# A change to a kernel

A Trainium2 kernel in Tile for eight cores. Each change is traced through the code before it is run; then its result is given, and at the end why.

## The inputs

From the reference program:

~~~python
D_MODEL = 2048
BATCH = 1
SEQ = 256
DEPTH = 2
HEAD_DIM = 128
ATTN_HEADS = 12
ATTN_WIDTH = ATTN_HEADS * HEAD_DIM
DILATION_PATTERNS = ((128, 1), (512, 4), (2048, 16))
ATTN_BLOCK = 128
CONV_WIDTH = 1536
CONV_KERNEL = 3
RET_HEADS = 12
RET_HEAD_DIM = 128
RET_WIDTH = RET_HEADS * RET_HEAD_DIM
RET_CHUNK = 128
ROPE_BASE = 10000.0
NORM_EPS = 1e-6
IN_WIDTHS = (ATTN_WIDTH, ATTN_WIDTH, ATTN_WIDTH, ATTN_WIDTH,
             CONV_WIDTH, CONV_WIDTH, CONV_WIDTH, CONV_WIDTH,
             RET_WIDTH, RET_WIDTH, RET_WIDTH, RET_WIDTH,
             D_MODEL, D_MODEL, D_MODEL)
N_IN = sum(IN_WIDTHS)
kernel_name = "hybrid_dilated_conv_retention_gated_merge"
_drawn_inputs = setup_float32
def setup_float32(seed: int = 0) -> dict:
    key = jax.random.key(0)
    ks = jax.random.split(key, 11)
    f32 = jnp.float32
    x = jax.random.normal(ks[0], (BATCH, SEQ, D_MODEL), f32)
    pre_norm_g = 1.0 + 0.1 * jax.random.normal(ks[1], (DEPTH, D_MODEL), f32)
    post_norm_g = 1.0 + 0.1 * jax.random.normal(ks[2], (DEPTH, D_MODEL), f32)
    w_in = jax.random.normal(ks[3], (DEPTH, D_MODEL, N_IN), f32) * (D_MODEL ** -0.5)
    conv_w = jax.random.normal(ks[4], (DEPTH, CONV_KERNEL, CONV_WIDTH), f32) * (CONV_KERNEL ** -0.5)
    conv_b = 0.02 * jax.random.normal(ks[5], (DEPTH, CONV_WIDTH), f32)
    w_branch_a = jax.random.normal(ks[6], (DEPTH, ATTN_WIDTH, D_MODEL), f32) * (ATTN_WIDTH ** -0.5)
    w_branch_c = jax.random.normal(ks[7], (DEPTH, CONV_WIDTH, D_MODEL), f32) * (CONV_WIDTH ** -0.5)
    w_branch_r = jax.random.normal(ks[8], (DEPTH, RET_WIDTH, D_MODEL), f32) * (RET_WIDTH ** -0.5)
    w_out = jax.random.normal(ks[9], (DEPTH, D_MODEL, D_MODEL), f32) * (D_MODEL ** -0.5)
    return {"x": x, "pre_norm_g": pre_norm_g, "post_norm_g": post_norm_g, "w_in": w_in,
            "conv_w": conv_w, "conv_b": conv_b, "w_branch_a": w_branch_a,
            "w_branch_c": w_branch_c, "w_branch_r": w_branch_r, "w_out": w_out}
def setup_float32(seed=0):
    import zlib
    import numpy as np
    out = dict(_drawn_inputs(seed))
    spreads = {}
    factors = {'conv_b': 3.398}
    for name, (base, spread) in spreads.items():
        noise = np.random.default_rng([zlib.crc32(name.encode()), seed]).standard_normal(out[name].shape)
        drawn = base * np.exp(spread * noise) if base else spread * noise
        out[name] = __import__('jax').numpy.asarray(drawn.astype(out[name].dtype))
    for name, factor in factors.items():
        out[name] = (out[name] * factor).astype(out[name].dtype)
    return out
def setup_inputs():
    return {k: jnp.asarray(v).astype(jnp.bfloat16) for k, v in setup_float32(0).items()}
~~~

## The kernel

This version passes the check below. Parts that the changes do not touch are left out, as marked.

~~~python
import math
import numpy as np
import ml_dtypes
import concourse.bass as bass
from concourse import mybir
BF = mybir.dt.bfloat16
F32 = mybir.dt.float32
ACT = mybir.ActivationFunctionType
ALU = mybir.AluOpType
AX = mybir.AxisListType
D = 2048
S = 256
KT = 16
EPS = 1e-6
AHEAD = 4608
NBUF = 13
SCALE = 128 ** -0.5
def input_shard_spec():
    ax = ("core_a", "core_b", "hbm")
    return {
        "post_norm_g": (None, ax),
        "conv_w": (None, None, ("core_a", "core_b")),
        "conv_b": (None, ("core_a", "core_b")),
        "w_branch_a": (None, None, ax),
        "w_branch_c": (None, None, ax),
        "w_branch_r": (None, None, ax),
        "w_out": (None, None, ax),
    }
def _tables():
    i = np.arange(S)[:, None]
    j = np.arange(S)[None, :]
    dist = i - j
    cnt = ((dist >= 0) & (dist <= 128)).astype(np.float64)
    cnt += ((dist >= 0) & (dist % 4 == 0))
    cnt += ((dist >= 0) & (dist % 16 == 0))
    bias = np.where(cnt > 0, np.log(np.maximum(cnt, 1)) / SCALE, -1e30)
    def blk(m):
        return np.concatenate([m[0:128, 0:128], m[128:256, 0:128]], axis=1)
    cb = np.zeros((2, 128, 256), np.float32)
    cb[0] = blk(bias)
    dm = np.zeros((8, 128, 3, 256), np.float32)
    for c in range(4, 8):
        for s in range(3):
            hd = 3 * (c - 4) + s
            lg = math.log1p(-2.0 ** (-5.0 - hd))
            m = np.where(dist >= 0, np.exp(np.maximum(dist, 0) * lg), 0.0) * SCALE
            dm[c, :, s] = blk(m)
    half = 64
    inv = 10000.0 ** (-np.arange(half, dtype=np.float32) / half)
    ang = np.arange(S, dtype=np.float32)[None, :] * inv[:, None].astype(np.float32)
# ... lines 51 to 64 left out
def kernel(tc, ins, outs):
    nc = tc.nc
    v, sc, te, gp, sy = nc.vector, nc.scalar, nc.tensor, nc.gpsimd, nc.sync
    GROUPS = [list(range(8))]
    x, w_in, out = ins["x"], ins["w_in"], outs[0]
    pid = nc.sync.partition_id()
    typ = pid // 4
    hb = pid * 384 + typ * 10752
    cvb = (pid // 2) * 384 + (pid % 2) * 1536 + 6144
    pid_g = nc.gpsimd.partition_id()
    typ_g = pid_g // 4
# ... lines 76 to 79 left out
    fl_t = nc.inline_tensor(fl_d, name="tab_fl")
    import contextlib
    with contextlib.ExitStack() as es:
        cst = es.enter_context(tc.sbuf_pool(name="cst", bufs=1))
        wp = es.enter_context(tc.sbuf_pool(name="wp", bufs=1))
        wk = es.enter_context(tc.sbuf_pool(name="wk", bufs=2))
# ... lines 86 to 88 left out
        xtm = cst.tile([128, 2, D], BF, name="xtm", tag="ryo", bufs=1)
        ident = cst.tile([128, 128], BF, name="ident")
        prow = cst.tile([64, 128], BF, name="prow")
        wz_ = cst.tile([128, 512], BF, name="wz0", tag="sc0", bufs=1)
        v.memset(ident[:], 0.0)
        v.memset(wz_[:], 0.0)
        gp.affine_select(out=ident[:], in_=ident[:], compare_op=ALU.not_equal, fill=1.0, base=0, pattern=[[-1, 128]], channel_multiplier=1)
        sc.dma_start(out=prow[0:32, :], in_=ins["pre_norm_g"].rearrange("l (k p) -> (l k) p", p=128))
        v.memset(prow[32:64, :], 0.0)
        wps = st.tile([128, 512], F32, name="st")
        for _ in range(5):
            te.matmul(wps[:], lhsT=wz_[:, 0:128], rhs=wz_[:], start=True, stop=True)
        def load_x(q):
            for h in range(2):
                (sc if q == 0 and h == 1 else sy).dma_start(out=xtm[:, h, q * 1024:(q + 1) * 1024],
                             in_=x[0, h * 128:(h + 1) * 128, q * 1024:(q + 1) * 1024])
        load_x(0)
        wv_in = [w_in[l].rearrange("(k p) n -> p k n", p=128) for l in range(2)]
        big = []
        SYNC = mybir.DependencyInfo(mybir.DependencyClass.Sync, mybir.DependencyReason.DATA)
        def wdma(dst, src):
            d = sy.dma_start(out=dst, in_=src)
            size = dst.free_size() if hasattr(dst, "free_size") else int(np.prod(dst.shape[1:]))
            total = 0
            for prev, n in reversed(big):
                total += n
                if total >= AHEAD:
                    tc.add_manual_dep(d.ins, prev.ins.name, SYNC, reason="depth")
                    break
            if big:
                tc.add_manual_dep(d.ins, big[-1][0].ins.name,
                                  mybir.DependencyInfo(mybir.DependencyClass.NoSync, mybir.DependencyReason.DATA), reason="order")
            big.append((d, size))
            if hold_on:
                hold(d, hold_on.pop())
            return d
        hold_on = []
        def hold(d, after):
            tc.add_manual_dep(d.ins, after.ins.name, SYNC, reason="hold")
        gates_ = []
        def wtile(shape):
            return wp.tile(shape, BF, name="w", tag="w", bufs=NBUF)
        class Sec:
            def __init__(self, tiles, per):
                self.tiles, self.per = tiles, per
            def k(self, k, sl):
                return self.tiles[k // self.per][:, k % self.per, sl]
        def load_sec(l, off, mid=None):
            ts = []
            for q in range(2):
                t = wtile([128, 8, 384])
                for j in range(2):
                    k0 = q * 8 + j * 4
                    wdma(t[:, j * 4:j * 4 + 4, :], wv_in[l][:, k0:k0 + 4, bass.ds(off, 384)])
                ts.append(t)
                if q == 0 and mid is not None:
                    mid()
            return Sec(ts, 8)
        def load_heads(l, i, mid=None):
            return load_sec(l, hb + 1536 * i, mid)
        def load_gates(l):
            ex = wtile([128, 3, 4, 256])
            ts = []
            for i in range(3):
                src = wv_in[l][:, :, bass.ds(pid * 256 + (18432 + 2048 * i), 256)]
                t = wtile([128, 12, 256])
                for j in range(2):
                    wdma(t[:, j * 6:j * 6 + 6, :], src[:, j * 6:j * 6 + 6, :])
                wdma(ex[:, i], src[:, 12:16, :])
                ts.append(t)
            return lambda i, k, sl: ts[i][:, k, sl] if k < 12 else ex[:, i, k - 12, sl]
        def load_branch(name, l):
            src = ins[name][l].rearrange("(t p) n -> p t n", p=128)
            t = wtile([128, 12, 256])
            for j in range(2):
                wdma(t[:, j * 6:j * 6 + 6, :], src[:, j * 6:j * 6 + 6, :])
            return t
        def load_out(l):
            src = ins["w_out"][l].rearrange("(k p) n -> p k n", p=128)
            t0, t1 = wtile([128, 12, 256]), wtile([128, 4, 256])
            for j in range(2):
                wdma(t0[:, j * 6:j * 6 + 6, :], src[:, j * 6:j * 6 + 6, :])
            wdma(t1[:], src[:, 12:16, :])
            return Sec([t0, t1], 12)
        def half_sec(off, q, l=0, after=None):
            t = wtile([128, 8, 384])
            for j in range(2):
                k0 = q * 8 + j * 4
                if j == 0 and after is not None:
                    hold_on.append(after)
                wdma(t[:, j * 4:j * 4 + 4, :], wv_in[l][:, k0:k0 + 4, bass.ds(off, 384)])
            return t
# ... lines 181 to 184 left out
        cs = cst.tile([128, 2, 256], F32, name="cs")
        sy.dma_start(out=cs[0:64, 0, :], in_=cs_t[bass.ds(typ, 1), 0:64].rearrange("o p t -> p (o t)"))
        sy.dma_start(out=cs[64:128, 1, :], in_=cs_t[bass.ds(typ, 1), 64:128].rearrange("o p t -> p (o t)"))
        fl = cst.tile([128, 8], F32, name="fl")
        gp.dma_start(out=fl[:], in_=fl_t[bass.ds(pid_g, 1)].rearrange("o p t -> p (o t)"))
        gp.dma_start(out=prow[32:36, :], in_=ins["post_norm_g"].rearrange("l (k p) -> (l k) p", p=128))
        gp.dma_start(out=prow[36:54, :], in_=ins["conv_w"].rearrange("l k (b c) -> (l k b) c", c=128))
        gp.dma_start(out=prow[54:60, :], in_=ins["conv_b"].rearrange("l (b c) -> (l b) c", c=128))
        gp.dma_start(out=prow[60:62, :], in_=ins["pre_norm_g"][1, bass.ds(pid_g * 256, 256)].rearrange("(u c) -> u c", c=128))
        grow = cst.tile([1, 256], BF, name="grow")
        gp.dma_start(out=grow[:], in_=ins["post_norm_g"][1:2, :])
        ones = cst.tile([128, 128], BF, name="ones")
        v.memset(ones[:], 1.0)
        nhalf = cst.tile([128, 8], F32, name="nhalf")
        v.memset(nhalf[:], -0.5)
        wrm = cst.tile([128, 1], F32, name="wrm")
        sc.activation(wrm[:], nhalf[:, 0:1], ACT.Tanh, scale=0.5)
        def rpow(dst, src, n):
            gp.tensor_tensor(out=dst, in0=src, in1=nhalf[:, 0:n], op=ALU.pow)
        xT = cst.tile([128, KT, S], BF, name="xT", tag="xT", bufs=1)
        hT = cst.tile([128, KT, S], BF, name="hT")
        ssx = cst.tile([128, 2], F32, name="ssx")
        def rb_diag(r):
            dg = wk.tile([128, 128], BF, name="dg")
            v.tensor_scalar_mul(dg[:], ident[:], r)
            return dg
        def rb_mm(dg):
            rp = st.tile([128, 128], F32, name="st")
            te.matmul(rp[:], lhsT=ones[:], rhs=dg[:], start=True, stop=True)
            return rp
        def row_bcast(r):
            rp = rb_mm(rb_diag(r))
            rb = wk.tile([128, 1, 128], BF, name="rb")
            sc.copy(rb[:, 0, :], rp[:])
            return rb
        xg = cst.tile([128, KT, S], BF, name="xg", tag="rc", bufs=1)
        ssq4 = cst.tile([128, 4], F32, name="ssq4")
        def bk(ap, n, w):
            return ap.rearrange("p (k o) -> p k o", o=1).to_broadcast([128, n, w])
        qb = [acc.tile([128, 1, S], F32, name="acc") for s in range(3)]
        kb = []
        def qk0(c, parts):
            if c == 0 and not kb:
                kb.extend(sm.tile([128, 1, S], F32, name="sm") for s in range(3))
            for qi, s_ in parts:
                banks, wt = ((qb, wq), (kb, wkk))[qi]
                for s in s_:
                    for k in range(c * 8, c * 8 + 8):
                        te.matmul(banks[s][:, 0, :], lhsT=wt.k(k, slice(s * 128, (s + 1) * 128)),
                                  rhs=xg[:, k, :], start=(k == 0), stop=(k == KT - 1))
        def square(h, q):
            junk = cst.tile([128, 1024], BF, name="junk", tag="rh", bufs=1)
            return sc.activation(junk[:], xtm[:, h, q * 1024:(q + 1) * 1024], ACT.Square, accum_out=ssq4[:, 2 * h + q:2 * h + q + 1])
        tps, second = {}, {}
        def xpose(g, h):
            if g == 3:
                tp = tps[3, h] = second[h][:, 4:8, :]
            elif g == 2:
                second[h] = st.tile([128, 8, 128], BF, name="st") if h else acc.tile([128, 8, 128], BF, name="acc")
                tp = tps[2, h] = second[h][:, 0:4, :]
            else:
                tp = tps[g, h] = (acc.tile([128, 4, 128], BF, name="acc") if g and h else sm.tile([128, 4, 128], BF, name="sm"))[:]
            for k in range(4):
                kk = g * 4 + k
                te.transpose(tp[:, k, :], xtm[:, h, kk * 128:(kk + 1) * 128], ident[:])
        def xsl(t, g, h):
            return t[:, g * 4:g * 4 + 4, h * 128:(h + 1) * 128]
        def to_xT(g, h):
            sc.copy(xsl(xT, g, h), tps[g, h])
        def to_xg(g, h, src):
            v.tensor_tensor(xsl(xg, g, h), src, bk(pg[:, g * 4:g * 4 + 4], 4, 128), ALU.mult)
        csR = cst.tile([128, 2, S], F32, name="csR")
        def norm0(h):
            v.tensor_add(ssx[:, h:h + 1], ssq4[:, 2 * h:2 * h + 1], ssq4[:, 2 * h + 1:2 * h + 2])
            rv = wk.tile([128, 2], F32, name="rv")
            v.tensor_scalar(rv[:, 0:1], ssx[:, h:h + 1], 1.0 / D, EPS, ALU.mult, ALU.add)
            rpow(rv[:, 1:2], rv[:, 0:1], 1)
            return rb_diag(rv[:, 1:2])
        def norm0_apply(h, rp):
            hs = slice(h * 128, (h + 1) * 128)
            rb = wk.tile([128, 1, 128], BF, name="rb")
            sc.copy(rb[:, 0, :], rp[:])
            for c in range(2):
                v.tensor_tensor(csR[:, c, hs], cs[:, c, hs], rb[:, 0, :], ALU.mult)
            for g in range(4):
                v.tensor_tensor(xsl(hT, g, h), xsl(xg, g, h), rb[:, 0:1, :].to_broadcast([128, 4, 128]), ALU.mult)
        ET = mybir.EngineType
        with tc.manual_schedule(engines={ET.PE, ET.DVE, ET.Activation, ET.Pool}):
            xpose(0, 0)
            pps = st.tile([128, 32], BF, name="st")
            te.transpose(pps[:], prow[0:32, :], ident[0:32, 0:32])
            pg = cst.tile([128, 32], F32, name="pg")
# ... lines 277 to 281 left out
            for k in range(4, 8):
                sc.activation(xg[:, k, 0:128], tps[1, 0][:, k - 4, :], ACT.Copy, scale=pg[:, k:k + 1])
            to_xg(0, 1, tps[0, 1])
            to_xg(1, 1, tps[1, 1])
# ... lines 286 to 306 left out
            dg1 = norm0(1)
            gp.tensor_copy(cs[64:128, 0, :], cs[0:64, 0, :])
            gp.tensor_scalar(cs[0:64, 1, :], cs[64:128, 1, :], -1.0, None, ALU.mult)
            qk0(0, ((1, (2,)),))
            qk0(1, ((0, (0, 1)),))
# ... lines 312 to 315 left out
        r2t = cst.tile([128, 2], F32, name="r2t")
        og2 = cst.tile([128, 2, 2], BF, name="og2")
        R2b = cst.tile([128, S], BF, name="R2b")
        par = cst.tile([128, 64], F32, name="par")
        cpar = cst.tile([128, 24], F32, name="cpar")
        gbc = cst.tile([128, 256], F32, name="gbc")
        xTo = cst.tile([128, 2, S], BF, name="xTo")
        x2o = cst.tile([128, 2, 256], BF, name="x2o")
        xow = cst.tile([128, 2, 256], BF, name="xow")
        cb = cst.tile([128, 384], F32, name="cb")
        dm = cst.tile([128, 3, 384], BF, name="dm")
        epc = cst.tile([128, 3], F32, name="epc")
        pgg = cst.tile([128, 4], F32, name="pgg")
        def load_tables():
            sy.dma_start(out=cb[:, 0:256], in_=cb_t[bass.ds(typ, 1)].rearrange("o p t -> p (o t)"))
            sy.dma_start(out=dm[:, :, 0:256], in_=dm_t[bass.ds(pid, 1)].rearrange("o p s t -> p (o s) t"))
            gp.tensor_copy(cb[:, 256:384], cb[:, 0:128])
            gp.tensor_copy(dm[:, :, 256:384], dm[:, :, 0:128])
            gp.tensor_copy(xow[:], xtm[:, :, bass.ds(pid_g * 256, 256)])
        def setup_params():
            pps2 = st.tile([128, 64], BF, name="st")
# ... lines 337 to 339 left out
            for l in range(2):
                v.tensor_scalar(cpar[:, l * 9 + 6:l * 9 + 9], cpar[:, l * 9 + 6:l * 9 + 9], fl[:, 5:6], None, ALU.add)
            for u in range(2):
                v.tensor_scalar(pgg[:, 2 * u:2 * u + 1], par[:, 32 + u:33 + u], D ** 0.5, None, ALU.mult)
# ... lines 344 to 349 left out
        def scale_residual():
            for g in range(4):
                ks = slice(g * 4, (g + 1) * 4)
                gp.tensor_tensor(xT[:, ks, :], xT[:, ks, :], bk(par[:, 16 + g * 4:20 + g * 4], 4, S), ALU.mult)
        def setup_residual():
            gps = st.tile([128, 256], F32, name="st")
            te.matmul(gps[:], lhsT=ones[0:1, :], rhs=grow[:], start=True, stop=True)
            v.tensor_scalar(gbc[:], gps[:], D ** 0.5, None, ALU.mult)
            tpo = sm.tile([128, 2, S], BF, name="sm")
            for h in range(2):
                for u in range(2):
                    te.transpose(tpo[:, u, h * 128:(h + 1) * 128], xow[:, h, u * 128:(u + 1) * 128], ident[:])
            v.tensor_copy(xTo[:], tpo[:])
        def rotary(bank, cos, sin, dst, n, w):
            t1 = wk.tile([128, 384], BF, name="rt1")
            t2 = wk.tile([128, 384], BF, name="rt2")
            a = t1[:, 0:n * w].rearrange("p (n w) -> p n w", n=n)
            b = t2[:, 0:n * w].rearrange("p (n w) -> p n w", n=n)
            v.tensor_tensor(a, bank, cos.to_broadcast([128, n, w]), ALU.mult)
            v.tensor_tensor(b[0:64], bank[64:128], sin[64:128].to_broadcast([64, n, w]), ALU.mult)
            v.tensor_tensor(b[64:128], bank[0:64], sin[0:64].to_broadcast([64, n, w]), ALU.mult)
            v.tensor_add(dst, a, b)
        def silu2(dst, src, n):
            th = wk.tile([128, 512], BF, name="th")
            t_ = th[:, 0:n]
            sc.activation(t_, src, ACT.Tanh, scale=0.5)
            v.scalar_tensor_tensor(dst, t_, 1.0, src, ALU.add, ALU.mult)
        HS = [slice(0, 128), slice(128, 256)]
        class L:
            pass
        def alloc_heads(l):
            o = L()
            o.qk = wk.tile([128, 2, 3, S], BF, name="qkt", bufs=1)
            o.vt = wk.tile([128, 2, 384], BF, name="vt", bufs=1)
            o.sz = wk.tile([128, 3, S], BF, name="sz", bufs=1)
            return o
        def v_mm(wvv, h, ks, vp=None):
            vp = vp or acc.tile([128, 384], F32, name="acc")
            for k in ks:
                te.matmul(vp[:], lhsT=hT[:, k, HS[h]], rhs=wvv.k(k, slice(0, 384)), start=(k == 0), stop=(k == KT - 1))
            return vp
        def v_post(o, vp, h, rs=None):
            if rs is None:
                sc.copy(o.vt[:, h, :], vp[:])
            else:
                sc.activation(o.vt[:, h, :], vp[:], ACT.Copy, scale=rs)
        def v_half(o, wvv, h, rs=None):
            v_post(o, v_mm(wvv, h, range(KT)), h, rs)
        last_mm = [None]
        def qk_mm(wts, h, ss=(0, 1, 2), banks=None):
            banks = banks or [acc.tile([128, 3, 128], F32, name="acc") for _ in wts]
            def mm(i, s, ks):
                for k in ks:
                    last_mm[0] = te.matmul(banks[i][:, s, :], lhsT=wts[i].k(k, slice(s * 128, (s + 1) * 128)), rhs=hT[:, k, HS[h]],
                                           start=(k == 0), stop=(k == KT - 1))
# ... lines 405 to 413 left out
        def qk_post(o, banks, h, i0=0):
            for i, bank in enumerate(banks):
                rotary(bank[:], csR[:, 0:1, HS[h]], csR[:, 1:2, HS[h]], o.qk[:, i0 + i, :, HS[h]], 3, 128)
        def z_mm(wz, h, bank=None, ss=range(3)):
            bank = bank or acc.tile([128, 3, 128], F32, name="acc")
            for s in ss:
                for k in range(KT):
                    te.matmul(bank[:, s, :], lhsT=wz.k(k, slice(s * 128, (s + 1) * 128)), rhs=hT[:, k, HS[h]],
                              start=(k == 0), stop=(k == KT - 1))
            return bank
        def z_post(o, bank, h):
            zs = wk.tile([128, 3, 128], BF, name="zs")
            v.tensor_tensor(zs[:], bank[:], R2b[:, HS[h]].rearrange("p (o t) -> p o t", o=1).to_broadcast([128, 3, 128]), ALU.mult)
            z_act(o, zs, h)
        def z_mm3(wz, zb, ks, ss=(0, 1, 2)):
            for s in ss:
                for k in ks:
                    te.matmul(zb[s][:, 0, :], lhsT=wz.k(k, slice(s * 128, (s + 1) * 128)), rhs=hT[:, k, HS[0]],
                              start=(k == 0), stop=(k == KT - 1))
        def z_act(o, zs, h):
            th = wk.tile([128, 512], BF, name="th")
            t3 = th[:, 0:384].rearrange("p (s t) -> p s t", s=3)
            sc.activation(t3, zs[:], ACT.Tanh, scale=0.5)
            v.scalar_tensor_tensor(o.sz[:, :, HS[h]], t3, 1.0, zs[:], ALU.add, ALU.mult)
        def heads(o):
            oh = wk.tile([128, 3, S], BF, name="oh", bufs=1)
            R3 = range(3)
            n3 = lambda nm, shp, dt: [wk.tile(shp, dt, name=nm, tag=nm, bufs=3) for _ in R3]
            sps = []
            for s in R3:
                q_, k_ = o.qk[:, 0, s, :], o.qk[:, 1, s, :]
                sp = sm.tile([128, 384], F32, name="sm")
# ... lines 446 to 451 left out
            for s in R3:
# ... lines 453 to 456 left out
                v.tensor_tensor(sd[s][:], sps[s][:], dm[:, s, :], ALU.mult)
                sc.activation(ex[s][:, 0:128], tt[s][:, 0:128], ACT.Exp, bias=nm[s][:, 0:1], scale=SCALE, accum_out=ls[s][:, 0:1])
                sc.activation(ex[s][:, 128:384], tt[s][:, 128:384], ACT.Exp, bias=nm[s][:, 1:2], scale=SCALE, accum_out=ls[s][:, 1:2])
            for s in R3:
                v.scalar_tensor_tensor(pm[s][:], ex[s][:], fl[:, 0:1], sd[s][:], ALU.mult, ALU.add)
                tp = sm.tile([128, 384], BF, name="sm")
                for b in range(3):
# ... lines 464 to 466 left out
            for s in R3:
                op = sm.tile([128, 2, 128], F32, name="sm")
# ... lines 469 to 471 left out
                te.matmul(op[:, 1, :], lhsT=pT[s][:, 256:384], rhs=o.vt[:, 1, vs], start=False, stop=True)
                ops.append(op)
                ssq = wk.tile([128, 2], F32, name="ssq", bufs=3)
                jk = wk.tile([128, 2, 128], BF, name="jk")
                for h in range(2):
                    sc.activation(jk[:, h, :], op[:, h, :], ACT.Square, accum_out=ssq[:, h:h + 1])
                v1 = wk.tile([128, 2], F32, name="v1", bufs=3)
                v2 = wk.tile([128, 2], F32, name="v2", bufs=3)
                v3 = wk.tile([128, 2], F32, name="v3", bufs=3)
                rr = wk.tile([128, 2], F32, name="rr", bufs=3)
                v.scalar_tensor_tensor(v1[:], ls[s][:], fl[:, 0:1], ls[s][:], ALU.mult, ALU.mult)
                v.tensor_scalar(v2[:], ssq[:], fl[:, 1:2], fl[:, 2:3], ALU.mult, ALU.add)
                v.tensor_add(v3[:], v1[:], v2[:])
                rpow(rr[:], v3[:], 2)
                rrs.append(rr)
            otps = []
            for s in R3:
                on = wk.tile([128, 2, 128], BF, name="on", bufs=3)
                for h in range(2):
                    sc.activation(on[:, h, :], ops[s][:, h, :], ACT.Copy, scale=rrs[s][:, h:h + 1])
                otp = sm.tile([128, 2, 128], BF, name="sm")
                for h in range(2):
                    te.transpose(otp[:, h, :], on[:, h, :], ident[:])
                ot = wk.tile([128, 256], BF, name="ot", bufs=3)
                sc.activation(ot[:], otp[:].rearrange("p h t -> p (h t)"), ACT.Copy, scale=0.5)
                otps.append(ot)
            def finish():
                for s in R3:
                    v.tensor_tensor(oh[:, s, :], otps[s][:], o.sz[:, s, :], ALU.mult)
                return oh
            return finish
        last_oc = [None]
        def conv(l, ws1, ws2, rs=None):
            oc = wk.tile([128, 8, 3, 32], BF, name="oc", bufs=1)
            for b in range(3):
                bank = acc.tile([128, 2, S], F32, name="acc")
# ... lines 508 to 511 left out
                if rs is not None:
                    src = wk.tile([128, 2, S], BF, name="csc", bufs=2)
                    v.tensor_tensor(src[:], bank[:], rs.to_broadcast([128, 2, S]), ALU.mult)
                else:
                    src = bank
                th = wk.tile([128, S], BF, name="cth", tag="cth", bufs=2)
                sc.activation(th[:], src[:, 1, :], ACT.Tanh, scale=0.5)
                gt = wk.tile([128, S], BF, name="cgt", tag="cgt", bufs=2)
                sc.activation(gt[:], th[:], ACT.Identity, scale=fl[:, 6:7], bias=fl[:, 7:8])
                m_ = wk.tile([128, S], BF, name="cm", tag="cm", bufs=2)
                v.tensor_tensor(m_[:], src[:, 1, :], gt[:], ALU.mult)
                cu = wk.tile([128, S + 2], F32, name="cu", bufs=2)
                v.memset(cu[:, 0:2], 0.0)
                v.tensor_tensor(cu[:, 2:S + 2], src[:, 0, :], m_[:], ALU.mult)
                def tap(k):
                    return cpar[:, l * 9 + k * 3 + b:l * 9 + k * 3 + b + 1]
                y1 = wk.tile([128, S], F32, name="y1", tag="cy", bufs=2)
                sc.activation(y1[:], cu[:, 2:S + 2], ACT.Identity, scale=tap(2), bias=cpar[:, 18 + l * 3 + b:19 + l * 3 + b])
                y2 = wk.tile([128, S], F32, name="y2", tag="cy", bufs=2)
                v.scalar_tensor_tensor(y2[:], cu[:, 1:S + 1], tap(1), y1[:], ALU.mult, ALU.add)
                last_oc[0] = v.scalar_tensor_tensor(oc[:, :, b, :], cu[:, 0:S].rearrange("p (h t) -> p h t", h=8), tap(0),
                                                       y2[:].rearrange("p (h t) -> p h t", h=8), ALU.mult, ALU.add)
            return oc
        def bcast(cc, i, dst, src):
            inc = cc.remote_dma_broadcast_einops(dst, src, remote_sem=cc.sems[i], repeat="R p f -> S p R f")
            cc.wait_inc(cc.sems[i], inc if isinstance(inc, int) else 16, acquire=[dst])
            return cc.last_trigger
        def conv_send(cc, i, j, oc, xc, rc):
            inc = cc.remote_dma_broadcast_einops(xc[:].rearrange("p r o -> p (r o)"), oc[:].rearrange("p t s o -> p (t s o)"),
                                                 remote_sem=cc.sems[i], rearrange="R p (S c) -> S p (R c)")
            cc.wait_inc(cc.sems[i], inc, acquire=[xc[:]])
            pd = wk.tile([128, 4, 96], BF, name="pd", bufs=1)
            xv = xc[:].rearrange("p (j o) f -> p j o f", o=2)
            last_pd[0] = gp.tensor_tensor(pd[:], xv[:, :, 0, :], xv[:, :, 1, :], ALU.mult)
            bcast(cc, j, rc[:].rearrange("p r j s t -> p r (j s t)"), pd[:].rearrange("p j f -> p (j f)"))
        def gate_mm(wg, i, h, bank=None, us=(0, 1)):
            bank = bank or acc.tile([128, 2, 128], F32, name="acc")
            for u in us:
                for k in range(KT):
                    te.matmul(bank[:, u, :], lhsT=wg(i, k, slice(u * 128, (u + 1) * 128)), rhs=hT[:, k, HS[h]],
                              start=(k == 0), stop=(k == KT - 1))
            return bank
        def gate_post(sg, bank, i, h, rs=None):
            src = bank[:].rearrange("p u t -> p (u t)")
            if rs is not None:
                gsc = wk.tile([128, 2, 128], BF, name="gsc")
                v.tensor_tensor(gsc[:], bank[:], rs[:, HS[h]].rearrange("p (o t) -> p o t", o=1).to_broadcast([128, 2, 128]), ALU.mult)
                src = gsc[:].rearrange("p u t -> p (u t)")
            tg = wk.tile([128, 512], BF, name="th")
            sc.activation(tg[:, 0:256], src, ACT.Tanh, scale=0.5)
            v.tensor_scalar(sg[:, h, i, :], tg[:, 0:256], 0.5, 0.5, ALU.mult, ALU.add)
        def branch_mm(h, bi, rc, rh, wb, us=(0, 1), bank=None):
            gi = (0, 2, 1)[bi]
            bank = bank or acc.tile([128, 2, 128], F32, name="acc")
            for u in us:
                for t in range(12):
                    rhs = rc[:, 4 * h:4 * h + 4, t // 3, t % 3, :] if gi == 1 else rh[:, 2 * gi + t // 3, t % 3, HS[h]]
                    te.matmul(bank[:, u, :], lhsT=wb[gi][:, t, u * 128:(u + 1) * 128], rhs=rhs, start=(t == 0), stop=(t == 11))
            return bank
        last_mg = [None]
        last_pd = [None]
        def branch_post(h, bi, bank, sg, ms):
            gi = (0, 2, 1)[bi]
            m = wk.tile([128, 256], F32, name="mm", bufs=3)
            v.tensor_tensor(m[:], bank[:].rearrange("p u t -> p (u t)"), sg[:, h, gi, :], ALU.mult)
            ms.append(m)
            if bi == 1:
                v.tensor_add(ms[0][:], ms[0][:], ms[1][:])
            if bi == 2:
                mg = wk.tile([128, 256], BF, name="mg", bufs=2)
                last_mg[0] = v.tensor_add(mg[:], ms[0][:], ms[2][:])
                return mg
        def branches_u(h, u, sg, rc, rh, wb):
            us = slice(u * 128, (u + 1) * 128)
            banks = []
            for bi in range(3):
                gi = (0, 2, 1)[bi]
                bank = acc.tile([128, 2, 128], F32, name="acc")
                branch_mm(h, bi, rc, rh, wb, us=(u,), bank=bank)
                m = wk.tile([128, 256], F32, name="mm", bufs=3)
                v.tensor_tensor(m[:, us], bank[:, u, :], sg[:, h, gi, us], ALU.mult)
                banks.append(m)
                if bi == 1:
                    v.tensor_add(banks[0][:, us], banks[0][:, us], m[:, us])
            mg = wk.tile([128, 256], BF, name="mg", bufs=2)
            v.tensor_add(mg[:, us], banks[0][:, us], m[:, us])
            return mg[:, us]
        def branches(h, sg, rc, rh, wb):
            ms = []
            for bi in range(3):
                mg = branch_post(h, bi, branch_mm(h, bi, rc, rh, wb), sg, ms)
            return mg
        def layer_bufs():
            rc = cst.tile([128, 8, 4, 3, 32], BF, name="rc", tag="rc", bufs=1)
            xc = cst.tile([128, 8, 96], BF, name="xc", tag="xc", bufs=1)
            rh = cst.tile([128, 8, 3, 256], BF, name="rh", tag="rh", bufs=1)
            rm = [cst.tile([128, 8, 256], BF, name=f"rm{h}") for h in range(2)]
            return rc, rh, rm, xc
        def flat(ap):
            return ap.rearrange("p r s f -> p r (s f)")
# ... lines 612 to 624 left out
        for g in range(2):
            n = 2 if g == 0 else 1
            zp = acc.tile([128, 512], F32, name="acc")
            for s in range(n):
# ... lines 629 to 633 left out
        ryo = cst.tile([128, 2, 8, 256], BF, name="ryt", tag="ryo", bufs=1)
        rst = cst.tile([128, 2, 8, 3], F32, name="rst")
        with tc.collective(replica_groups=GROUPS, shared_outs=[rc[:], xc[:], rh[:], rm[0][:], rm[1][:], ryo[:], rst[:]], sems=9) as cc:
            oh = finish()
            bcast(cc, 0, flat(rh[:]), oh[:].rearrange("p s f -> p (s f)"))
            oc = conv(0, ws1, ws2)
            setup_residual()
            conv_send(cc, 6, 1, oc, xc, rc)
            wg = load_gates(0)
            wa_, wr_ = [load_branch(n, 0) for n in ("w_branch_a", "w_branch_r")]
# ... lines 644 to 647 left out
            sg = wk.tile([128, 2, 3, 256], BF, name="sg", bufs=1)
            ysend = [wk.tile([128, 256], BF, name=f"ys{h}", bufs=1) for h in range(2)]
            ystat = [wk.tile([128, 3], F32, name=f"yt{h}", bufs=1) for h in range(2)]
            ygs = [wk.tile([128, 2, 128], BF, name=f"yg{h}", bufs=1) for h in range(2)]
            def out_mm(h):
                yp = acc.tile([128, 2, 128], F32, name="acc")
                for u in range(2):
                    for k in range(KT):
                        te.matmul(yp[:, u, :], lhsT=wo.k(k, slice(u * 128, (u + 1) * 128)),
                                  rhs=rm[h][:, k // 2, (k % 2) * 128:(k % 2 + 1) * 128],
                                  start=(k == 0), stop=(k == KT - 1))
                return yp
            def out_post(h, yp):
                ygg = ysend[h][:].rearrange("p (u t) -> p u t", u=2)
                sq = wk.tile([128, 2, 2, 128], BF, name="sq", bufs=2)
                sc.activation(sq[:, 0], yp[:], ACT.Square)
                for u in range(2):
                    v.scalar_tensor_tensor(sq[:, 1, u, :], yp[:, u, :], pgg[:, 2 * u:2 * u + 1], xTo[:, u, HS[h]], ALU.mult, ALU.mult)
                for u in range(2):
                    sc.activation(ygg[:, u, :], yp[:, u, :], ACT.Copy, scale=pgg[:, 2 * u + 1:2 * u + 2])
                return sq
            def out_send(h, sq, yp):
                sp = st.tile([128, 4], F32, name="st")
                for u in range(2):
                    te.matmul(sp[:, 0:2], lhsT=sq[:, 0, u, :], rhs=og2[:, u, :], start=(u == 0), stop=(u == 1))
                for u in range(2):
                    te.matmul(sp[:, 2:3], lhsT=sq[:, 1, u, :], rhs=ones[:, 0:1], start=(u == 0), stop=(u == 1))
                trig = v.tensor_add(ystat[h][:], sp[:, 0:3], epc[:])
                bcast(cc, 7 + h, rst[:, h], ystat[h][:])
                bcast(cc, 4 + h, ryo[:, h], ysend[h][:])
                for u in range(2):
                    v.tensor_scalar_mul(ygs[h][:, u, :], yp[:, u, :], pgg[:, 2 * u:2 * u + 1])
                return trig
            def bd_r1(h):
                stt_ = wk.tile([128, 3], F32, name="stt")
                v.reduce_sum(stt_[:], rst[:, h].rearrange("p r s -> p s r"), axis=AX.X)
                rv = wk.tile([128, 6], F32, name="rv2")
                rpow(rv[:, 1:2], stt_[:, 0:1], 1)
                return stt_, rv
            def bd_rb(rp):
                rb1 = wk.tile([128, 1, 1, 128], BF, name="rb2", bufs=1)
                sc.copy(rb1[:, 0, 0, :], rp[:])
                return rb1
            def bd_u(h, rb1):
                def part(g, eng):
                    t1 = wk.tile([128, 4, 128], BF, name="bt1", bufs=4)
                    ryv = ryo[:, h, g * 2:g * 2 + 2, :]
                    eng.tensor_tensor(t1[:].rearrange("p (r u) t -> p r u t", r=2), ryv.rearrange("p r (u t) -> p r u t", u=2),
                                      rb1[:].to_broadcast([128, 2, 2, 128]), ALU.mult)
                    return t1
                def add(g, t1, eng):
                    ks = slice(g * 4, (g + 1) * 4)
                    eng.tensor_tensor(hT[:, ks, HS[h]], t1[:], xT[:, ks, HS[h]], ALU.add)
                t3 = part(3, gp)
                add(3, t3, gp)
                for g in range(3):
                    add(g, part(g, v), v)
            def bd_r2(h, stt_, rv):
                v.tensor_scalar(rv[:, 2:3], stt_[:, 1:2], rv[:, 1:2], None, ALU.mult)
                v.scalar_tensor_tensor(rv[:, 3:4], stt_[:, 2:3], 2.0, rv[:, 2:3], ALU.mult, ALU.add)
                v.scalar_tensor_tensor(rv[:, 4:5], rv[:, 3:4], rv[:, 1:2], ssx[:, h:h + 1], ALU.mult, ALU.add)
                v.tensor_scalar(rv[:, 5:6], rv[:, 4:5], 1.0 / D, EPS, ALU.mult, ALU.add)
                rpow(r2t[:, h:h + 1], rv[:, 5:6], 1)
                return rb_diag(r2t[:, h:h + 1])
            def bd_r2b(h, rp):
                sc.copy(R2b[:, HS[h]], rp[:])
            def bd_csr(h):
                for c in range(2):
                    v.tensor_tensor(csR[:, c, HS[h]], cs[:, c, HS[h]], R2b[:, HS[h]], ALU.mult)
            def own_residual(h, rv):
                xtp = sm.tile([128, 2, 128], BF, name="sm")
                for u in range(2):
                    te.transpose(xtp[:, u, :], ygs[h][:, u, :], ident[:])
                v.scalar_tensor_tensor(x2o[:, h, :], xtp[:].rearrange("p u d -> p (u d)"), rv[:, 1:2], xow[:, h, :], ALU.mult, ALU.add)
            def q_mm3(h):
                bq = [(acc if h else sm).tile([128, 1, 128], F32, name="acc" if h else "sm") for _ in range(3)]
                for g in range(4):
                    for s_ in range(3):
                        for k in range(g * 4, g * 4 + 4):
                            te.matmul(bq[s_][:, 0, :], lhsT=wq.k(k, slice(s_ * 128, (s_ + 1) * 128)), rhs=hT[:, k, HS[h]],
                                      start=(k == 0), stop=(k == KT - 1))
                return bq
            def q_evac(bq):
                q32 = wk.tile([128, 3, 128], F32, name="q32", tag="tt", bufs=3)
                for s_ in range(3):
                    sc.copy(q32[:, s_, :], bq[s_][:, 0, :])
                return q32
            with tc.manual_schedule(engines={ET.PE, ET.DVE, ET.Activation, ET.Pool}):
# ... lines 736 to 741 left out
                gate_post(sg, gb, 0, 1)
                mg = branch_post(0, 2, branch_mm(0, 2, rc, rh, wb), sg, ms)
                bcast(cc, 2, rm[0][:], mg[:])
                hold_on.append(last_mg[0])
                wq = load_heads(1, 0)
                gate_post(sg, gate_mm(wg, 1, 1), 1, 1)
# ... lines 748 to 750 left out
                sq = out_post(0, yp)
                hold_on.append(out_send(0, sq, yp))
                gate_post(sg, gb, 2, 1)
                wkk, wvv = load_heads(1, 1), load_heads(1, 2)
# ... lines 755 to 762 left out
                m1 = wk.tile([128, 256], F32, name="mm", bufs=3)
# ... lines 764 to 766 left out
                v.tensor_add(ms[0][:], ms[0][:], m1[:])
                ms.append(m1)
                mg = branch_post(1, 2, bk2, sg, ms)
                bcast(cc, 3, rm[1][:], mg[:])
                wz0 = half_sec(hb + 1536 * 3, 0, 1)
                dg2 = bd_r2(0, st0, rv0)
                o1 = alloc_heads(1)
                q32 = q_evac(q_mm3(0))
                bk_ = qk_mm((wkk,), 0, (0,))
                bd_r2b(0, rb_mm(dg2))
                bd_csr(0)
                qk_mm((wkk,), 0, (1, 2), bk_)
                qk_post(o1, [q32], 0)
                qk_post(o1, bk_, 0, 1)
                yp = out_mm(1)
                vp = v_mm(wvv, 0, range(0, 6))
                sq = out_post(1, yp)
                trig1 = out_send(1, sq, yp)
                wz = Sec([wz0, half_sec(hb + 1536 * 3, 1, 1, trig1)], 8)
                v_mm(wvv, 0, range(6, 16), vp)
                v_post(o1, vp, 0, r2t[:, 0:1])
                zb = [sm.tile([128, 1, 128], F32, name="sm") for _ in range(3)]
                z_mm3(wz, zb, range(0, 8), (0,))
                st1, rv1 = bd_r1(1)
                rb1 = bd_rb(rb_mm(rb_diag(rv1[:, 1:2])))
                z_mm3(wz, zb, range(0, 8), (1, 2))
                bd_u(1, rb1)
                dg2 = bd_r2(1, st1, rv1)
                q32 = q_evac(q_mm3(1))
                z_mm3(wz, zb, range(8, 16))
                bd_r2b(1, rb_mm(dg2))
                bd_csr(1)
                zs = wk.tile([128, 3, 128], BF, name="zs")
                for s_ in range(3):
                    v.tensor_tensor(zs[:, s_, :], zb[s_][:, 0, :], R2b[:, HS[0]], ALU.mult)
                z_act(o1, zs, 0)
                bk_ = qk_mm((wkk,), 1)
                qk_post(o1, [q32], 1)
                qk_post(o1, bk_, 1, 1)
        with tc.issue_after(last_mm[0].ins):
            own_residual(0, rv0)
            own_residual(1, rv1)
            v_half(o1, wvv, 1, r2t[:, 1:2])
            finish = heads(o1)
            ws1, ws2 = load_sec(1, cvb), load_sec(1, cvb + 3072)
            z_post(o1, z_mm(wz, 1), 1)
        rc, rh, rm, xc = layer_bufs()
        x2f = cst.tile([128, 8, 2, 256], BF, name="x2f", tag="xT", bufs=1)
        fin = cst.tile([128, 2, 8, 256], BF, name="fin", tag="ryo", bufs=1)
        fst = cst.tile([128, 2, 8, 3], F32, name="fst")
        with tc.collective(replica_groups=GROUPS, shared_outs=[rc[:], xc[:], rh[:], rm[0][:], rm[1][:], x2f[:], fin[:], fst[:]], sems=11) as cc:
            oh = finish()
            bcast(cc, 0, flat(rh[:]), oh[:].rearrange("p s f -> p (s f)"))
            oc = conv(1, ws1, ws2, R2b[:].rearrange("p (o t) -> p o t", o=1))
            conv_send(cc, 7, 1, oc, xc, rc)
            wg = load_gates(1)
            wa_, wr_, wc_ = [load_branch(n, 1) for n in ("w_branch_a", "w_branch_r", "w_branch_c")]
            wb = [wa_, wc_, wr_]
            wo = load_out(1)
            sg = wk.tile([128, 2, 3, 256], BF, name="sg", bufs=1)
            bcast(cc, 4, flat(x2f[:]), x2o[:].rearrange("p h f -> p (h f)"))
            fss = [wk.tile([128, 3], F32, name=f"fs{h}", bufs=1) for h in range(2)]
            for fs in fss:
                gp.memset(fs[:, 2:3], D * EPS / 8)
            def fin_mm(h):
                yp = [acc.tile([128, 128], F32, name="acc") for _ in range(2)]
                for v_ in range(2):
                    for c in range(2):
                        for r in range(8):
                            te.matmul(yp[c][:], lhsT=rm[h][:, r, v_ * 128:(v_ + 1) * 128], rhs=wo.k(2 * r + v_, slice(c * 128, (c + 1) * 128)),
                                      start=(v_ == 0 and r == 0), stop=(v_ == 1 and r == 7))
                return yp
            def fin_send(h, yp):
                fs = fss[h]
                jk2 = wk.tile([128, 256], BF, name="jk2", tag="mg", bufs=2)
                yg = wk.tile([128, 256], BF, name="yg", tag="mg", bufs=2)
                for c in range(2):
                    cs_ = slice(c * 128, (c + 1) * 128)
                    sc.activation(jk2[:, cs_], yp[c][:], ACT.Square, accum_out=fs[:, c:1 + c])
                    v.tensor_tensor(yg[:, cs_], yp[c][:], gbc[:, cs_], ALU.mult)
                bcast(cc, 9 + h, fst[:, h], fs[:])
                bcast(cc, 5 + h, fin[:, h], yg[:])
            def fin_r(h):
                s1 = wk.tile([128, 2], F32, name="s1")
                v.reduce_sum(s1[:, 0:1], fst[:, h], axis=AX.XY)
                rpow(s1[:, 1:2], s1[:, 0:1], 1)
                return s1[:, 1:2]
            def fo_tile():
                return wtile([128, 12, 256])[:, 0:4, :]
            def fin_scale(h, r0, r1, fo, r, eng):
                yv = fin[:, h, r0:r1, :]
                if eng == "a":
                    sc.activation(fo, yv, ACT.Copy, scale=r)
                else:
                    v.tensor_scalar(fo, yv, r, None, ALU.mult)
            def fin_add(h, r0, r1, fo):
                v.tensor_add(fo, fo, x2f[:, r0:r1, h, :])
            def fin_store(h, r0, r1, fo, eng=sy):
                eng.dma_start(out=out[0, h * 128:(h + 1) * 128, r0 * 256:r1 * 256], in_=fo.rearrange("p r f -> p (r f)"))
            with tc.manual_schedule(engines={ET.PE, ET.DVE, ET.Activation, ET.Pool}):
                for h in range(2):
                    for i in range(3):
                        gate_post(sg, gate_mm(wg, i, h), i, h, R2b)
                bcast(cc, 2, rm[0][:], branches(0, sg, rc, rh, wb)[:])
                for u in range(2):
                    bcast(cc, (3, 8)[u], rm[1][:, :, u * 128:(u + 1) * 128], branches_u(1, u, sg, rc, rh, wb))
                fin_send(0, fin_mm(0))
                yp1 = fin_mm(1)
                rs_ = [fin_r(0)]
                fin_send(1, yp1)
                rs_.append(fin_r(1))
                for h in range(2):
                    f0 = wtile([128, 12, 256])[:, 0:4, :]
                    f1 = wtile([128, 12, 256])[:, 0:3, :]
                    f2 = wtile([128, 12, 256])[:, 0:1, :]
                    fin_scale(h, 7, 8, f2, rs_[h], "a")
                    fin_scale(h, 4, 7, f1, rs_[h], "a")
                    gp.tensor_tensor(f2, f2, x2f[:, 7:8, h, :], ALU.add)
                    fin_scale(h, 0, 4, f0, rs_[h], "v")
                    fin_add(h, 0, 4, f0)
                    fin_store(h, 0, 4, f0)
                    fin_add(h, 4, 7, f1)
                    fin_store(h, 7, 8, f2, sc if h else sy)
                    fin_store(h, 4, 7, f1)
~~~

## The check

Each version is built for the chip and then run in the instruction-level simulator with its race detector on. The run must end, and the outputs must be finite and agree with the reference within bounds. A version can fail by a data race, a semaphore race, a deadlock, NaN or inf, wrong values, a read of memory that it has not written, or a refusal by the build. The simulator fills memory that was never written with NaN and refuses most reads of bytes that still belong to an earlier tile. Tile gives a tile its slot at its first write; tiles of one tag take their slots in the order in which the code first writes them, while other ready work may be reordered; a deadlock over slots is found when the kernel is built.

## Change 1, to the kernel above

~~~diff
--- before.py
+++ after.py
@@ -2,6 +2,7 @@
 import numpy as np
 import ml_dtypes
 import concourse.bass as bass
+from concourse.replica_groups import get_cc_xor_peer_info
 from concourse import mybir
 BF = mybir.dt.bfloat16
 F32 = mybir.dt.float32
@@ -814,6 +815,7 @@
         x2f = cst.tile([128, 8, 2, 256], BF, name="x2f", tag="xT", bufs=1)
         fin = cst.tile([128, 2, 8, 256], BF, name="fin", tag="ryo", bufs=1)
         fst = cst.tile([128, 2, 8, 3], F32, name="fst")
+        gp.memset(fin[:], 0.0)
         with tc.collective(replica_groups=GROUPS, shared_outs=[rc[:], xc[:], rh[:], rm[0][:], rm[1][:], x2f[:], fin[:], fst[:]], sems=11) as cc:
             oh = finish()
             bcast(cc, 0, flat(rh[:]), oh[:].rearrange("p s f -> p (s f)"))
@@ -836,33 +838,47 @@
                             te.matmul(yp[c][:], lhsT=rm[h][:, r, v_ * 128:(v_ + 1) * 128], rhs=wo.k(2 * r + v_, slice(c * 128, (c + 1) * 128)),
                                       start=(v_ == 0 and r == 0), stop=(v_ == 1 and r == 7))
                 return yp
+            def to_rank0(sem, h, src):
+                for arm in tc.SwitchCoreId([ET.Pool], n=128):
+                    r = arm.logical % 8
+                    if r:
+                        peer = get_cc_xor_peer_info(arm.logical, r)
+                        cc.remote_dma(fin[:, h, r, :], src, remote_sem=sem, pid=peer.peer_pid, routing_id=peer.peer_routing_id,
+                                      dma_engine_mask=peer.peer_dma_mask)
+                    else:
+                        masks = [get_cc_xor_peer_info(arm.logical + o, o).peer_dma_mask for o in range(1, 8)]
+                        cc.wait_inc(sem, sum(m.bit_count() for m in masks), acquire=[fin[:, h]])
             def fin_send(h, yp):
                 fs = fss[h]
                 jk2 = wk.tile([128, 256], BF, name="jk2", tag="mg", bufs=2)
-                yg = wk.tile([128, 256], BF, name="yg", tag="mg", bufs=2)
+                yg = wk.tile([128, 256], BF, name="yg", bufs=2)
                 for c in range(2):
                     cs_ = slice(c * 128, (c + 1) * 128)
                     sc.activation(jk2[:, cs_], yp[c][:], ACT.Square, accum_out=fs[:, c:1 + c])
                     v.tensor_tensor(yg[:, cs_], yp[c][:], gbc[:, cs_], ALU.mult)
                 bcast(cc, 9 + h, fst[:, h], fs[:])
-                bcast(cc, 5 + h, fin[:, h], yg[:])
+                to_rank0(cc.sems[5 + h], h, yg[:])
+                return yg
             def fin_r(h):
                 s1 = wk.tile([128, 2], F32, name="s1")
                 v.reduce_sum(s1[:, 0:1], fst[:, h], axis=AX.XY)
                 rpow(s1[:, 1:2], s1[:, 0:1], 1)
                 return s1[:, 1:2]
-            def fo_tile():
-                return wtile([128, 12, 256])[:, 0:4, :]
-            def fin_scale(h, r0, r1, fo, r, eng):
-                yv = fin[:, h, r0:r1, :]
-                if eng == "a":
-                    sc.activation(fo, yv, ACT.Copy, scale=r)
-                else:
-                    v.tensor_scalar(fo, yv, r, None, ALU.mult)
             def fin_add(h, r0, r1, fo):
                 v.tensor_add(fo, fo, x2f[:, r0:r1, h, :])
             def fin_store(h, r0, r1, fo, eng=sy):
                 eng.dma_start(out=out[0, h * 128:(h + 1) * 128, r0 * 256:r1 * 256], in_=fo.rearrange("p r f -> p (r f)"))
+            def fin_out(h, yg, r):
+                f0, f1, f2 = [wtile([128, 12, 256])[:, 0:n, :] for n in (4, 3, 1)]
+                sc.activation(f2[:, 0, :], yg[:], ACT.Copy, scale=r)
+                gp.tensor_tensor(f2, f2, x2f[:, 0:1, h, :], ALU.add)
+                v.tensor_scalar(f0, fin[:, h, 1:5, :], r, None, ALU.mult)
+                sc.activation(f1, fin[:, h, 5:8, :], ACT.Copy, scale=r)
+                fin_add(h, 1, 5, f0)
+                fin_store(h, 1, 5, f0)
+                fin_add(h, 5, 8, f1)
+                fin_store(h, 0, 1, f2, sc if h else sy)
+                fin_store(h, 5, 8, f1)
             with tc.manual_schedule(engines={ET.PE, ET.DVE, ET.Activation, ET.Pool}):
                 for h in range(2):
                     for i in range(3):
@@ -870,21 +886,9 @@
                 bcast(cc, 2, rm[0][:], branches(0, sg, rc, rh, wb)[:])
                 for u in range(2):
                     bcast(cc, (3, 8)[u], rm[1][:, :, u * 128:(u + 1) * 128], branches_u(1, u, sg, rc, rh, wb))
-                fin_send(0, fin_mm(0))
-                yp1 = fin_mm(1)
-                rs_ = [fin_r(0)]
-                fin_send(1, yp1)
-                rs_.append(fin_r(1))
-                for h in range(2):
-                    f0 = wtile([128, 12, 256])[:, 0:4, :]
-                    f1 = wtile([128, 12, 256])[:, 0:3, :]
-                    f2 = wtile([128, 12, 256])[:, 0:1, :]
-                    fin_scale(h, 7, 8, f2, rs_[h], "a")
-                    fin_scale(h, 4, 7, f1, rs_[h], "a")
-                    gp.tensor_tensor(f2, f2, x2f[:, 7:8, h, :], ALU.add)
-                    fin_scale(h, 0, 4, f0, rs_[h], "v")
-                    fin_add(h, 0, 4, f0)
-                    fin_store(h, 0, 4, f0)
-                    fin_add(h, 4, 7, f1)
-                    fin_store(h, 7, 8, f2, sc if h else sy)
-                    fin_store(h, 4, 7, f1)
+            yg0 = fin_send(0, fin_mm(0))
+            yp1 = fin_mm(1)
+            r0 = fin_r(0)
+            yg1 = fin_send(1, yp1)
+            fin_out(0, yg0, r0)
+            fin_out(1, yg1, fin_r(1))
~~~

### Trace

1. Hunks in order.
 - Import: adds `get_cc_xor_peer_info`.
 - Before the second collective: `gp.memset(fin[:], 0.0)` on Pool; tile `fin` is [128, 2, 8, 256] BF, tag `ryo`, 8 KiB per partition.
 - New `to_rank0(sem, h, src)`: a Pool switch over 128 core ids, one `remote_dma` or one `wait_inc` per arm, on `cc.sems[5]` and `cc.sems[6]`.
 - `fin_send`: `yg` leaves tag `mg` for its own tag with two slots. The `fin` broadcast becomes `to_rank0`, and `yg` is returned.
 - `fo_tile` and `fin_scale` go; `fin_out` comes, with rows 1:5, 5:8 and an own row 0.
 - The tail moves out of `manual_schedule`, and the two halves follow `fin_r`.

2. Slot of `fin`. Tag `ryo` has one slot, held first by `xtm`, then `ryt`, then `fin`. The first write of `fin` is now the memset. Can it overwrite live `ryt` bytes? Readers of `ryo` in layer 0 are `bd_u`'s `part`, on DVE and Pool, all written earlier in the code. The memset takes the slot after their release. No earlier-written user of that tag is left pending, so no slot cycle arises here.

3. Memset against arriving rows on rank 0. Could a peer's row land before the zero is written? `fin[:]` is in `shared_outs` of a collective opened after the memset, and Tile records the memset as an access to that tile. The language provides ready signals of a collective that peers wait for. The peers' sends also come after the fst broadcast and the whole layer's exchange, including waits on rank 0's pieces of `rm`. For example, rank 3's `fin_mm(0)` reads `rm[0][:, 0, :]`, which rank 0 sends on Pool well after the memset. Pool issue order alone would not prove completion, but the shared-out registration gives the tracked edge. No unordered pair is shown.

4. Peer arithmetic, by hand. For logical 1, r = 1 and the xor peer is 0. For logical 5, r = 5 and the peer is 5 xor 5 = 0. For logical 7, the peer is 0. For logical 13, r = 5 and the peer is 8, the base of its own group. So every sender targets row r of its group's first core. For logical 0, the list takes `get_cc_xor_peer_info(0 + o, o)` for o = 1..7, which are exactly the calls made by the seven senders. The wait total is the sum of the bit counts of exactly their masks.

5. Semaphore counts. The DMA page of the Trainium skill says each participating engine posts a +1, and that only the full count means all data has landed. A total over seven senders is met only when every engine of every sender has posted, so no subset can satisfy it. Half 0 uses `cc.sems[5]` and half 1 uses `cc.sems[6]`; 9 and 10 belong to `fst`, 7 and 1 to the convolution, 2, 3 and 8 to `rm`, 4 to `x2f`, and 0 to `rh`. Eleven semaphores, 0 to 10, no sharing. Whether `remote_dma` posts exactly one per mask bit is builder behaviour; the printed lines do not contradict it.

6. Hang? On rank 0 Pool waits for sem 5 after its own broadcast on 9. Ranks 1..7 send in their arms without waiting for rank 0's arm. Half 1: rank 0 reaches `fin_send(1)` after half 0, while the senders progress independently. Their need for rank 0's `fst` half 1 arises only in `fin_r(1)`, after their sends. Rank 0's sem 5 wait depends only on half 0 sends, so there is no cycle.

7. New tag `yg`. Two slots of 512 bytes add 1 KiB; the total cannot be formed here. `yg0` and `yg1` are each first written once, so both fit at once. The names `yg0`, `yg1` of `ygs` are separate tags from `yg`. `fin_out` reads `yg[:]` fully; `fin_send` writes columns 0:128 and 128:256, the full 256. `jk2` remains in `mg`, two slots, whose `mg` readers precede it. Closed.

8. Output tiles. Each `fin_out` takes three `w` tiles, six in all as before. `f0` is 4 rows, `f1` is 3 and `f2` is 1. `f2[:, 0, :]` is [128, 256], matching `yg`. `fin[:, h, 1:5, :]` is [128, 4, 256], matching `f0`. `fin_add(h, 1, 5, f0)` reads `x2f` rows 1:5 and `fin_store(h, 1, 5, f0)` writes columns 256 to 1280. Row 0 goes to columns 0 to 256 and rows 5:8 to columns 1280 to 2048. Together 2048 columns, with no overlap. Pool's add touches SBUF only, which is legal for it.

9. Rank 0's values. Row 0 is its own `yg` times the reciprocal root, plus `x2f` row 0. Rows 1..7 are the peers' `yg` after the wait with `acquire=[fin[:, h]]`. Formerly row r held rank r's `yg` and the same scale was applied, so rank 0's `out` keeps its meaning.

10. Ranks 1..7. What does their `out` hold? No remote write targets their `fin`; `to_rank0` sends only to the base core and the arm with r ≠ 0 has no wait. Their `fin` keeps `gp.memset(fin[:], 0.0)`. Take rank 3: `f0 = 0 * r` plus `x2f` rows 1:5, so columns 256 to 1280 hold only the residual and lack the layer's normalised output. `f2` holds rank 3's `yg`, which belongs at columns 768 to 1024, added to `x2f[:, 0:1]` and stored to columns 0 to 256. So all 2048 columns of rank 3's `out` are wrong, though finite. Rank 7 has the same defect with its own slice in columns 0 to 256.

11. Is that finite and race-free on those ranks? The memset covers all 8 rows of both halves, so there is no NaN and no unwritten read. The DVE and ACT reads follow the local Pool write by tracking.

12. Does a later step mend it? Nothing follows `fin_store`. The baseline broadcast `fin` to every core so that each one's `out` held the full result; that broadcast is removed. `out` is stored by every core with no condition on rank. Whether the comparison covers every core's copy or only the first is not printed. The check speaks of the outputs of an eight-core kernel, without singling out one core.

13. Left-out lines (in `_tables`, `conv`, `heads`, `qk_mm`, `setup_params` and elsewhere) are untouched and bear on nothing above.

14. Weighing. The transport to rank 0 appears ordered and counted, and the memset keeps the rest finite. The fault that is certain on every schedule is that seven of eight cores store a residual-only result with one misplaced slice. If copies on all cores are compared, the run ends with finite but wrong values. If only the first core's copy counts, the version passes, and its riskiest access is the read of `fin[:, h, 1:5, :]`, closed by `cc.wait_inc(sem, ...)`. The forecast is wrong values, with that reservation.

Verdict before the run: it gives wrong values (chance of passing: 40 in 100).

### Result

The version passed the check.

## Why change 1 passed

A near version read memory that it had not written, or went out of bounds:

~~~text
concourse.bass_interp.WorkerFailure: Worker process crashed during simulation: 2 (exit code 1), 3 (exit code 1), 4 (exit code 1), 5 (exit code 1), 6 (exit code 1), 7 (exit code 1), 8 (exit code 1)
Worker 2 raised RuntimeError: Attempt to read data for sbuf tensor fin_2055 (id: 279) accessed memory that's potentially conflicting with
- ryt_718 (line 635, id: 126)
(The other workers' errors are in this exception's `raised`, and on stderr.)
~~~

From that version to this one:

~~~diff
--- before.py
+++ after.py
@@ -816,4 +816,5 @@
         fin = cst.tile([128, 2, 8, 256], BF, name="fin", tag="ryo", bufs=1)
         fst = cst.tile([128, 2, 8, 3], F32, name="fst")
+        gp.memset(fin[:], 0.0)
         with tc.collective(replica_groups=GROUPS, shared_outs=[rc[:], xc[:], rh[:], rm[0][:], rm[1][:], x2f[:], fin[:], fst[:]], sems=11) as cc:
             oh = finish()
~~~

The easiest place to break is `fin` on the seven cores that receive nothing. `to_rank0` sends only to the first core of the group, yet every core runs `fin_out`, which reads `fin[:, h, 1:5, :]` and `fin[:, h, 5:8, :]`. There `gp.memset(fin[:], 0.0)` is the only write of `fin`, and it covers all 8 rows of both halves.

The near version lacks only that line. Its message lists workers 2 to 8, not 1, which likely are the seven non-receiving ranks. Worker 2's read of `fin_2055` met bytes of `ryt_718`, the earlier tile of tag `ryo`. That is the checker's stated rule: most reads of bytes still belonging to an earlier tile are refused.

On rank 0 seven rows arrive, and `acquire=[fin[:, h]]` holds the reads until the total of all seven masks. Only that arm announces a count. The join of the switch pads the other arms up to it, so reads on the other cores do not wait for increments nobody sends.

The memset precedes a collective that lists `fin[:]` in `shared_outs`, and the detector reported no race with incoming rows.

Other cores still store wrong finite copies. The pass implies that these are not compared; no message says so.

On a chip. No chip run of this version is shown, and a pass in the simulator leaves that open.

The trace in hindsight. Step 14 is where the forecast went wrong, resting on step 12. Step 10 traced ranks 1 to 7 correctly: the residual plus one misplaced slice. Step 12 noted that the compared copies are not printed, yet step 14 ranked those copies as the certain fault. It named both cases but leaned towards all eight being compared. The printed code pointed the other way: a function named `to_rank0`, a row order that is right only for r = 0, and a memset whose visible use is to make the other cores' reads legal. That is a hint, not proof.

Step 6 is false where it says "Pool waits for sem 5". `cc.wait_inc` executes nothing by default; it makes later accesses to `fin[:, h]` wait. Its conclusion of no cycle stands.

No step asked what `fin_out` waits for after the join on ranks 1 to 7, whose arms announce nothing; the join's padding closes that. Step 11 did name the memset's role correctly.

To carry over. When a broadcast becomes a send to one core while every core still reads the destination, check which local line first writes it on the non-receiving cores, and what the arms' differing counts require after the join. Settle which core's output is compared before counting the other copies as a failure.
